# Step plan of the mixers phase: how a unit's selected-branch steps are interleaved with the look-ahead work

A Trainium2 kernel in raw Bass, reviewed for correctness before it was run.

## The reference

~~~python
import numpy as np
import jax
import jax.numpy as jnp
from jax import lax
D_MODEL = 1024
BATCH = 1
SEQ = 2048
DEPTH = 1
HEAD_DIM = 64
RET_WIDTH = D_MODEL // 4
RET_HEADS = RET_WIDTH // HEAD_DIM
RET_CHUNK = 128
CONV_WIDTH = D_MODEL // 4
CONV_K = 3
NSA_WIDTH = D_MODEL // 2
NSA_HEADS = NSA_WIDTH // HEAD_DIM
NSA_KV_GROUPS = 2
NSA_HPG = NSA_HEADS // NSA_KV_GROUPS
NSA_KV_WIDTH = NSA_KV_GROUPS * HEAD_DIM
CMP_LEN = 32
CMP_STRIDE = 16
SLC_LEN = 64
SLC_TOPK = 8
SLC_QBLOCK = 32
WIN_LEN = 256
WIN_QBLOCK = 128
MIX_WIDTH = RET_WIDTH + CONV_WIDTH + NSA_WIDTH
D_FF = 4 * D_MODEL
XPOS_BASE = 10000.0
EPS = 1e-6
NEG_INF = -1e30
FORCE_BONUS = 1e4
IN_WIDTHS = (RET_WIDTH,) * 4 + (CONV_WIDTH,) * 3 + (NSA_WIDTH,) + (NSA_KV_WIDTH,) * 6 + (3 * NSA_HEADS,)
IN_WIDTH = sum(IN_WIDTHS)
kernel_name = 'hybrid_retnet_shortconv_nsa_block'
def rms_norm(x, gain=None):
    xf = x.astype(jnp.float32)
    y = xf * lax.rsqrt(jnp.mean(xf * xf, axis=-1, keepdims=True) + EPS)
    if gain is not None:
        y = y * gain.astype(jnp.float32)
    return y.astype(x.dtype)
def masked_softmax(scores, mask):
    s = jnp.where(mask, scores.astype(jnp.float32), NEG_INF)
    p = jnp.exp(s - jnp.max(s, axis=-1, keepdims=True)) * mask
    return p / jnp.maximum(jnp.sum(p, axis=-1, keepdims=True), 1e-30)
def xpos_rotate(x, cos, sin):
    x1 = x[..., 0::2]
    x2 = x[..., 1::2]
    rot = jnp.stack((-x2, x1), axis=-1).reshape(x.shape)
    return x * cos + rot * sin
def retention(q, k, v, g):
    b, s, _ = q.shape
    h, d, c = RET_HEADS, HEAD_DIM, RET_CHUNK
    n = s // c
    pos = jnp.arange(s, dtype=jnp.float32)
    inv_freq = 1.0 / (XPOS_BASE ** jnp.linspace(0.0, 1.0, d // 2, dtype=jnp.float32))
    ang = jnp.repeat(pos[:, None] * inv_freq[None, :], 2, axis=-1)[:, None, :]
    cos = jnp.cos(ang).astype(q.dtype)
    sin = jnp.sin(ang).astype(q.dtype)
    qh = xpos_rotate(q.reshape(b, s, h, d), cos, sin)
    kh = xpos_rotate(k.reshape(b, s, h, d), cos, sin) * (d ** -0.5)
    def to_chunks(t):
        return t.reshape(b, n, c, h, d).transpose(0, 3, 1, 2, 4)
    qc, kc, vc = to_chunks(qh), to_chunks(kh), to_chunks(v.reshape(b, s, h, d))
    log_gamma = jnp.log(1.0 - 2.0 ** (-5.0 - jnp.arange(h, dtype=jnp.float32)))
    idx = jnp.arange(c, dtype=jnp.float32)
    rel = idx[:, None] - idx[None, :]
    intra_decay = jnp.where(rel >= 0, jnp.exp(log_gamma[:, None, None] * jnp.maximum(rel, 0.0)), 0.0)
    scores = jnp.einsum('bhncd,bhnmd->bhncm', qc, kc) * intra_decay[:, None]
    intra = jnp.einsum('bhncm,bhnmd->bhncd', scores, vc)
    k_decay = jnp.exp(log_gamma[:, None] * (c - 1.0 - idx))[:, None, :, None]
    q_decay = jnp.exp(log_gamma[:, None] * (idx + 1.0))[:, None, :, None]
    chunk_decay = jnp.exp(log_gamma * c)[:, None, None]
    kv = jnp.einsum('bhncd,bhnce->nbhde', kc * k_decay, vc)
    def step(state, kv_n):
        return state * chunk_decay + kv_n, state
    _, prev = lax.scan(step, jnp.zeros(kv.shape[1:], kv.dtype), kv)
    cross = jnp.einsum('bhncd,nbhde->bhnce', qc * q_decay, prev)
    o = (intra + cross).transpose(0, 2, 3, 1, 4).reshape(b, s, h, d)
    o = rms_norm(o).reshape(b, s, h * d)
    return (jax.nn.silu(g) * o).astype(q.dtype)
def short_conv(b_gate, c_gate, h_in, conv_w):
    u = c_gate * h_in
    y = lax.conv_general_dilated(u, conv_w[:, None, :].astype(u.dtype), window_strides=(1,),
                                 padding=[(CONV_K - 1, 0)], dimension_numbers=('NWC', 'WIO', 'NWC'),
                                 feature_group_count=u.shape[-1])
    return b_gate * y
def nsa(q, k_c, v_c, k_s, v_s, k_w, v_w, gate_logits, q_gain, k_gain,
        pe_k, w1_k, w2_k, pe_v, w1_v, w2_v):
    b, s, _ = q.shape
    G, hpg, d = NSA_KV_GROUPS, NSA_HPG, HEAD_DIM
    qh = rms_norm(q.reshape(b, s, G, hpg, d), q_gain) * (d ** -0.5)
    qh = qh.transpose(0, 2, 3, 1, 4)
    t_pos = jnp.arange(s)
    def kv_heads(t):
        return t.reshape(b, s, G, d)
    n_cmp = (s - CMP_LEN) // CMP_STRIDE + 1
    win_idx = np.arange(n_cmp)[:, None] * CMP_STRIDE + np.arange(CMP_LEN)[None, :]
    def compress(t, pe, w1, w2):
        blocks = kv_heads(t)[:, win_idx] + pe[None, None, :, None, :]
        flat = blocks.transpose(0, 1, 3, 2, 4).reshape(b, n_cmp, G, CMP_LEN * d)
        return jax.nn.silu(flat @ w1) @ w2
    k_cmp = rms_norm(compress(k_c, pe_k, w1_k, w2_k), k_gain)
    v_cmp = compress(v_c, pe_v, w1_v, w2_v)
    cmp_end = jnp.arange(n_cmp) * CMP_STRIDE + CMP_LEN - 1
    cmp_mask = cmp_end[None, :] <= t_pos[:, None]
    p_cmp = masked_softmax(jnp.einsum('bghsd,bngd->bghsn', qh, k_cmp), cmp_mask)
    o_cmp = jnp.einsum('bghsn,bngd->bghsd', p_cmp.astype(v_cmp.dtype), v_cmp)
    n_slc = s // SLC_LEN
    n_sel = min(SLC_TOPK, n_slc)
    cs = np.arange(n_cmp)[:, None] * CMP_STRIDE
    ss = np.arange(n_slc)[None, :] * SLC_LEN
    overlap = np.clip(np.minimum(cs + CMP_LEN, ss + SLC_LEN) - np.maximum(cs, ss), 0, None)
    overlap = jnp.asarray(overlap.astype(np.float32) / CMP_LEN)
    imp = jnp.einsum('bghsn,nj->bgsj', p_cmp, overlap)
    t_blk = t_pos // SLC_LEN
    j = jnp.arange(n_slc)
    eligible = j[None, :] <= t_blk[:, None]
    forced = (j[None, :] == 0) | (j[None, :] == t_blk[:, None]) | (j[None, :] == t_blk[:, None] - 1)
    sel_score = jnp.where(eligible, imp + FORCE_BONUS * forced, -1.0)
    _, sel_idx = lax.top_k(sel_score, n_sel)
    ks_blk = rms_norm(kv_heads(k_s), k_gain).transpose(0, 2, 1, 3).reshape(b, G, n_slc, SLC_LEN, d)
    vs_blk = kv_heads(v_s).transpose(0, 2, 1, 3).reshape(b, G, n_slc, SLC_LEN, d)
    gather = jax.vmap(jax.vmap(lambda blocks, ix: blocks[ix]))
    nq = s // SLC_QBLOCK
    n_keys = n_sel * SLC_LEN
    q_sw = qh.reshape(b, G, hpg, nq, SLC_QBLOCK, d).transpose(3, 0, 1, 2, 4, 5)
    idx_sw = sel_idx.reshape(b, G, nq, SLC_QBLOCK, n_sel).transpose(2, 0, 1, 3, 4)
    def sel_block(args):
        q_b, idx_b, blk = args
        t = blk * SLC_QBLOCK + jnp.arange(SLC_QBLOCK)
        k_g = gather(ks_blk, idx_b).reshape(b, G, SLC_QBLOCK, n_keys, d)
        v_g = gather(vs_blk, idx_b).reshape(b, G, SLC_QBLOCK, n_keys, d)
        key_pos = (idx_b[..., None] * SLC_LEN + jnp.arange(SLC_LEN)).reshape(b, G, SLC_QBLOCK, n_keys)
        mask = (key_pos <= t[:, None])[:, :, None]
        p = masked_softmax(jnp.einsum('bghqd,bgqkd->bghqk', q_b, k_g), mask)
        return jnp.einsum('bghqk,bgqkd->bghqd', p.astype(v_g.dtype), v_g)
    o_slc = lax.map(sel_block, (q_sw, idx_sw, jnp.arange(nq)))
    o_slc = o_slc.transpose(1, 2, 3, 0, 4, 5).reshape(b, G, hpg, s, d)
    nb = s // WIN_QBLOCK
    nw = WIN_LEN // WIN_QBLOCK
    def band(t):
        tp = jnp.pad(t.transpose(0, 2, 1, 3), ((0, 0), (0, 0), (WIN_LEN, 0), (0, 0)))
        tp = tp.reshape(b, G, nb + nw, WIN_QBLOCK, d)
        return jnp.concatenate([tp[:, :, i:i + nb] for i in range(nw + 1)], axis=3)
    kw_band = band(rms_norm(kv_heads(k_w), k_gain))
    vw_band = band(kv_heads(v_w))
    q_win = qh.reshape(b, G, hpg, nb, WIN_QBLOCK, d)
    qpos = jnp.arange(nb)[:, None] * WIN_QBLOCK + jnp.arange(WIN_QBLOCK)[None, :]
    kpos = jnp.arange(nb)[:, None] * WIN_QBLOCK - WIN_LEN + jnp.arange((nw + 1) * WIN_QBLOCK)[None, :]
    kp = kpos[:, None, :]
    qp = qpos[:, :, None]
    win_mask = (kp <= qp) & (kp > qp - WIN_LEN) & (kp >= 0)
    p_win = masked_softmax(jnp.einsum('bghiqd,bgikd->bghiqk', q_win, kw_band), win_mask)
    o_win = jnp.einsum('bghiqk,bgikd->bghiqd', p_win.astype(vw_band.dtype), vw_band).reshape(b, G, hpg, s, d)
    gates = jax.nn.sigmoid(gate_logits.astype(jnp.float32)).reshape(b, s, NSA_HEADS, 3).astype(q.dtype)
    def to_bshd(o):
        return o.transpose(0, 3, 1, 2, 4).reshape(b, s, NSA_HEADS, d)
    o = (gates[..., 0:1] * to_bshd(o_cmp) + gates[..., 1:2] * to_bshd(o_slc)
         + gates[..., 2:3] * to_bshd(o_win))
    return o.reshape(b, s, NSA_WIDTH)
def setup_inputs(seed: int = 0) -> dict:
    key = jax.random.key(seed)
    ks = jax.random.split(key, 18)
    f32 = jnp.float32
    def nrm(k, shape, scale):
        return jax.random.normal(k, shape, f32) * scale
    return {
        'x': nrm(ks[0], (BATCH, SEQ, D_MODEL), 1.0),
        'norm_mix': 1.0 + nrm(ks[1], (DEPTH, D_MODEL), 0.05),
        'w_in': nrm(ks[2], (DEPTH, D_MODEL, IN_WIDTH), D_MODEL ** -0.5),
        'conv_w': nrm(ks[3], (DEPTH, CONV_K, CONV_WIDTH), CONV_K ** -0.5),
        'nsa_q_norm': 1.0 + nrm(ks[4], (DEPTH, HEAD_DIM), 0.05),
        'nsa_k_norm': 1.0 + nrm(ks[5], (DEPTH, HEAD_DIM), 0.05),
        'cmp_pe_k': nrm(ks[6], (DEPTH, CMP_LEN, HEAD_DIM), 0.1),
        'cmp_w1_k': nrm(ks[7], (DEPTH, CMP_LEN * HEAD_DIM, HEAD_DIM), (CMP_LEN * HEAD_DIM) ** -0.5),
        'cmp_w2_k': nrm(ks[8], (DEPTH, HEAD_DIM, HEAD_DIM), HEAD_DIM ** -0.5),
        'cmp_pe_v': nrm(ks[9], (DEPTH, CMP_LEN, HEAD_DIM), 0.1),
        'cmp_w1_v': nrm(ks[10], (DEPTH, CMP_LEN * HEAD_DIM, HEAD_DIM), (CMP_LEN * HEAD_DIM) ** -0.5),
        'cmp_w2_v': nrm(ks[11], (DEPTH, HEAD_DIM, HEAD_DIM), HEAD_DIM ** -0.5),
        'w_out': nrm(ks[12], (DEPTH, MIX_WIDTH, D_MODEL), MIX_WIDTH ** -0.5),
        'norm_mlp': 1.0 + nrm(ks[13], (DEPTH, D_MODEL), 0.05),
        'w_up': nrm(ks[14], (DEPTH, D_MODEL, D_FF), D_MODEL ** -0.5),
        'w_down': nrm(ks[15], (DEPTH, D_FF, D_MODEL), D_FF ** -0.5),
    }
def reference(x, norm_mix, w_in, conv_w, nsa_q_norm, nsa_k_norm, cmp_pe_k, cmp_w1_k, cmp_w2_k,
              cmp_pe_v, cmp_w1_v, cmp_w2_v, w_out, norm_mlp, w_up, w_down):
    split_points = [int(v) for v in np.cumsum(IN_WIDTHS)[:-1]]
    for l in range(DEPTH):
        h = rms_norm(x, norm_mix[l])
        z = jnp.einsum('bsd,de->bse', h, w_in[l])
        (r_q, r_k, r_v, r_g, c_b, c_c, c_h, n_q, n_kc, n_vc, n_ks, n_vs, n_kw, n_vw, n_g) = jnp.split(
            z, split_points, axis=-1)
        y_ret = retention(r_q, r_k, r_v, r_g)
        y_conv = short_conv(c_b, c_c, c_h, conv_w[l])
        y_nsa = nsa(n_q, n_kc, n_vc, n_ks, n_vs, n_kw, n_vw, n_g, nsa_q_norm[l], nsa_k_norm[l],
                    cmp_pe_k[l], cmp_w1_k[l], cmp_w2_k[l], cmp_pe_v[l], cmp_w1_v[l], cmp_w2_v[l])
        mixed = jnp.concatenate([y_ret, y_conv, y_nsa], axis=-1)
        x = x + jnp.einsum('bse,ed->bsd', mixed, w_out[l])
        h = rms_norm(x, norm_mlp[l])
        x = x + jnp.einsum('bsf,fd->bsd', jnp.square(jax.nn.relu(jnp.einsum('bsd,df->bsf', h, w_up[l]))), w_down[l])
    return x
_drawn_inputs = setup_inputs
def setup_inputs(seed=0):
    import zlib
    import numpy as np
    out = dict(_drawn_inputs(seed))
    spreads = {}
    factors = {'nsa_q_norm': 8.0, 'nsa_k_norm': 8.0, 'cmp_pe_k': 8.0, 'cmp_pe_v': 3.375}
    for name, (base, spread) in spreads.items():
        noise = np.random.default_rng([zlib.crc32(name.encode()), seed]).standard_normal(out[name].shape)
        drawn = base * np.exp(spread * noise) if base else spread * noise
        out[name] = jnp.asarray(drawn.astype(out[name].dtype))
    for name, factor in factors.items():
        out[name] = (out[name] * factor).astype(out[name].dtype)
    return out
~~~

## The kernel before

This version deadlocked:

~~~text
DeadlockException: Deadlock detected!
simulate(): machine quiescent with 13 timeline(s) still parked — deadlock:
  core 0 I-12705: parked on SemWait { wait: SyncWait { sync_type: semaphore, id: 178, ant_name: Some("mix_score_read"), wait_mode: sem_ge_imm, wait_value: Some(83), wait_reg: None }, receive_overhead_ns: 12 }
  core 0 I-4432: parked on SemWait { wait: SyncWait { sync_type: semaphore, id: 191, ant_name: Some("mix_nsa_mixed"), wait_mode: sem_ge_imm, wait_value: Some(10), wait_reg: None }, receive_overhead_ns: 0 }
  core 0 I-4891: parked on SemWait { wait: SyncWait { sync_type: semaphore, id: 168, ant_name: Some("mix_o_ready"), wait_mode: sem_ge_imm, wait_value: Some(7), wait_reg: None }, receive_overhead_ns: 35 }
  core 0 I-4893: parked on DeviceAcquire { device: Engine { engine: Pool, component: WAIT_STAGE }, role: OTHER, parts: DeviceParts { mask: 65535, mode: 0 } }
  core 0 I-4895: parked on DeviceAcquire { device: Engine { engine: Pool, component: WAIT_STAGE }, role: OTHER, parts: DeviceParts { mask: 65535, mode: 0 } }
  core 0 I-4897: parked on DeviceAcquire { device: Engine { engine: Pool, component: WAIT_STAGE }, role: OTHER, parts: DeviceParts { mask: 65535, mode: 0 } }
  core 0 I-4899: parked on DeviceAcquire { device: Engine { engine: Pool, component: WAIT_STAGE }, role: OTHER, parts: DeviceParts { mask: 65535, mode: 0 } }
[cut]
~~~

Parts that the change does not touch are left out, as marked.

~~~python
from contextlib import ExitStack
import numpy as np
import concourse.bass as bass
from concourse import mybir
ALU = mybir.AluOpType
ACT = mybir.ActivationFunctionType
F32 = mybir.dt.float32
F32R = mybir.dt.float32r
BF16 = mybir.dt.bfloat16
AX_X = mybir.AxisListType.X
P = 128
BANK = 512
EPS = 1e-6
class Space:
    def __init__(self, nc, stack, phase):
        self.nc, self.stack, self.phase = nc, stack, phase
    def sb(self, name, shape, dt=F32):
        return self.stack.enter_context(self.nc.sbuf_tensor(f"{self.phase}_{name}", shape, dt))
    def ps(self, name, shape, dt=F32):
        return self.stack.enter_context(self.nc.psum_tensor(f"{self.phase}_{name}", shape, dt))
    def sem(self, name):
        return self.stack.enter_context(self.nc.semaphore(f"{self.phase}_{name}"))
    def sems(self, name, n):
        return [self.sem(f"{name}{i}") for i in range(n)]
def projection_phase(nc, x, norm_mix, w_in, identity, z):
    S, D = x.shape
    N = w_in.shape[1]
    KT = D // P
    HALVES = 2
    TT = S // P // HALVES
    NB = 9
    BW = N // NB
    RING = 3
    GB = D // BANK
    ZR = 4
    XR = 4
    assert HALVES == 2 and NB // RING == 3
    assert BW * NB == N and BW % 2 == 0 and NB % RING == 0 and TT % ZR == 0
    with ExitStack() as stack:
# ... lines 40 to 78 left out
        def _(sp):
            AHEAD = RING - 1
# ... lines 81 to 290 left out
MASKED = -1e30
HEAD = 64
RET_HEADS = 4
GROUPS = 2
HPG = 4
NSA_HEADS = GROUPS * HPG
STRIDE, CMP_LEN, SLC_LEN, TOPK = 16, 32, 64, 8
RQ, RK, RV, RG = 0, 256, 512, 768
CB_, CC, CH = 1024, 1280, 1536
NQ = 1792
NKC, NVC, NKS, NVS, NKW, NVW = 2304, 2432, 2560, 2688, 2816, 2944
NG = 3072
WIN_TILES = 256 // P + 1
WR = WIN_TILES + 1
QR = 3
MAX_ROW = 96
VROWS = HEAD + 2
BLOCK_ROWS = 64
# ... lines 309 to 329 left out
def compress_phase(nc, z, weights, conv_w, q_gain, k_gain, tables, consts, keys_a, keys_b, values):
    S = z.shape[0]
    NT = S // P
    NBLK = S // SLC_LEN
    NW = (S - CMP_LEN) // STRIDE + 1
    KINDS = 2
    with ExitStack() as stack:
# ... lines 337 to 380 left out
        packT = m.sem("packT")
        out_a = m.sem("keys_a_set")
        dve_done = m.sem("dve_done")
        pool_done = m.sem("pool_done")
        block = stack.enter_context(nc.Block())
        TOTAL = 16 * KINDS * 3 * GROUPS
        CONSTS = 8
        @block.sync
        def _(sp):
            sp.dma_start(ident[:, :], tables["identity"]).then_inc(ident_in, 16)
            sp.dma_start(kv[:, :, :], z[:, NKC:NKC + KINDS * P].rearrange("(t p) c -> p t c", p=P)).then_inc(kv_in, 16)
            sp.wait_ge(cleared, 1)
            for j, (pe_, w1_, w2_) in enumerate(weights):
                for g in range(GROUPS):
                    rows = slice(g * HEAD, (g + 1) * HEAD)
                    sp.dma_start(w1[rows, j, :, rows], w1_.rearrange("(l d) e -> d l e", d=HEAD)).then_inc(loaded, 16)
                    sp.dma_start(w2[rows, j, rows], w2_).then_inc(loaded, 16)
                    sp.dma_start(pe_rows[0:CMP_LEN, j, g, :], pe_).then_inc(loaded, 16)
            sp.dma_start(block_rows[BLOCK_ROWS:BLOCK_ROWS + NBLK, :], tables["block_rows"]).then_inc(consts_in, 16)
            sp.dma_start(consts.decay[:, :, :], tables["decay"]).then_inc(consts_in, 16)
            sp.dma_start(consts.row_decay[:, :, :], tables["row_decay"]).then_inc(consts_in, 16)
            for k in range(3):
                sp.dma_start(consts.conv_taps[:, k, :], conv_w[k].partition_broadcast(P)).then_inc(consts_in, 16)
            sp.dma_start(consts.q_gains[:, :], q_gain.partition_broadcast(P)).then_inc(consts_in, 16)
            sp.dma_start(consts.k_gains[:, :], k_gain.partition_broadcast(P)).then_inc(consts_in, 16)
            sp.wait_ge(values_cleared, 1)
            for g in range(GROUPS):
                sp.dma_start(values[:, g, HEAD:], tables["overlap"]).then_inc(overlap_in, 16)
            sp.wait_ge(overlap_in, 16 * GROUPS)
            sp.wait_ge(consts_in, 16 * CONSTS)
        @block.gpsimd
        def _(pool):
            link = chain(pool, pool_done)
            def mask(tensor, pattern, base, channel):
                link(nc.gpsimd.memset(tensor[:, :], 0.0))
                link(nc.gpsimd.affine_select(out=tensor[:, :], in_=tensor[:, :], compare_op=ALU.is_ge,
                                             fill=MASKED, base=base, pattern=pattern,
                                             channel_multiplier=channel))
            link(nc.gpsimd.memset(values[:, :, :], 0.0))
            link(nc.gpsimd.memset(pack[:, :, :], 0.0))
            nc.gpsimd.memset(neg_half[:, :], -0.5).then_inc(values_cleared, 1)
            pool.wait_ge(values_cleared, 1)
            link(nc.gpsimd.memset(consts.kz[:, :, :], 0.0))
            link(nc.gpsimd.memset(consts.zk[:, :, :], 0.0))
            link(nc.gpsimd.memset(consts.ones[:, :].bitcast(F32), 1.0))
            link(nc.gpsimd.memset(consts.v_s[:, :, :, HEAD:], 1.0))
            link(nc.gpsimd.memset(consts.v_w[:, :, :, HEAD:], 1.0))
            for t in (consts.qa_w, consts.qa_s):
                link(nc.gpsimd.memset(t[64:, :, :, :].bitcast(F32), 0.0))
            link(nc.gpsimd.memset(consts.ka_w[64:, :, :].bitcast(F32), 0.0))
            for t in (consts.ka_w, consts.ka_s):
                link(nc.gpsimd.memset(t[MAX_ROW:MAX_ROW + 1, :, :].bitcast(F32), 1.0))
            mask(consts.cmp_mask, [[1, S]], -(CMP_LEN - 1), -STRIDE)
            mask(consts.causal, [[1, P]], 0, -1)
            mask(consts.beyond, [[-1, P]], -1, 1)
            link(nc.gpsimd.memset(consts.ident_bf[:, :], 0.0))
            link(nc.gpsimd.affine_select(out=consts.ident_bf[:, :], in_=consts.ident_bf[:, :],
                                         compare_op=ALU.not_equal, fill=1.0, base=0, pattern=[[-1, P]],
                                         channel_multiplier=1))
            pool.wait_ge(squares, 1)
            link(nc.gpsimd.tensor_scalar(mean[:, :], ssq[:, :], 1.0 / HEAD, EPS, ALU.mult, ALU.add))
            nc.gpsimd.tensor_tensor(rstd[:, :], mean[:, :], neg_half[:, :], ALU.pow).then_inc(powered, 1)
        @block.tensor
        def _(pe):
            pe.wait_ge(ident_in, 16)
            pe.wait_ge(kv_in, 16)
            for q in range(KINDS * NT // 4):
                j, t0 = divmod(4 * q, NT)
                if q == len(banks):
                    pe.wait_ge(copied, 1)
                for t in range(4):
                    mm = nc.tensor.transpose(banks[q % len(banks)][:, t * P:(t + 1) * P],
                                             kv[:, t0 + t, j * P:(j + 1) * P], ident[:, :])
                mm.then_inc(transposed, 1)
            pe.wait_ge(loaded, TOTAL)
            for j in range(KINDS):
                mm = nc.tensor.transpose(bias_ps[:, j * P:(j + 1) * P], pe_rows[:, j, :, :].rearrange("p g d -> p (g d)"),
                                         ident[:, :])
            mm.then_inc(pe_T, 1)
            pe.wait_ge(copied, KINDS * NT // 4)
            for j in range(KINDS):
                for l in range(CMP_LEN):
                    mm = nc.tensor.matmul(banks[1 + j][:, 0:NW], w1[:, j, l, :],
                                          kvT[:, j, l:l + (NW - 1) * STRIDE + 1:STRIDE],
                                          start=l == 0, stop=l == CMP_LEN - 1)
                mm.then_inc(first, 1)
                if j == 0:
                    pe.wait_ge(pe_copied, 1)
                    for kind in range(KINDS):
                        for l in range(CMP_LEN):
                            mm = nc.tensor.matmul(bias_ps[:, 2 * P + kind:2 * P + kind + 1], w1[:, kind, l, :],
                                                  peT[:, kind, l:l + 1], start=l == 0, stop=l == CMP_LEN - 1)
                    mm.then_inc(bias_sum, 1)
            pe.wait_ge(silu_done, 1)
            for j in range(KINDS):
                mm = nc.tensor.matmul(banks[5][0:NW, j * P:(j + 1) * P], act_out[:, j, 0:NW], w2[:, j, :],
                                      start=True, stop=True)
            mm.then_inc(second, 1)
            pe.wait_ge(packed, 1)
            for g in range(GROUPS):
                mm = nc.tensor.transpose(banks[6][:, g * P:(g + 1) * P], pack[:, g, :], ident[:, :])
            mm.then_inc(packT, 1)
        @block.scalar
        def _(act):
            for n in range(KINDS * NT // 4):
                act.wait_ge(transposed, n + 1)
                j, t0 = divmod(4 * n, NT)
                nc.scalar.copy(kvT[:, j, t0 * P:(t0 + 4) * P], banks[n % len(banks)][:, :]).then_inc(copied, 1)
            act.wait_ge(consts_in, 16 * CONSTS)
            for g in range(GROUPS):
                nc.scalar.copy(consts.ka_s[BLOCK_ROWS:BLOCK_ROWS + NBLK, g, :],
                               block_rows[BLOCK_ROWS:BLOCK_ROWS + NBLK, :])
            nc.scalar.mul(consts.q_gains[:, :], consts.q_gains[:, :], HEAD ** -0.5)
            act.wait_ge(bias_set, 1)
            for j in range(KINDS):
                act.wait_ge(first, j + 1)
                nc.scalar.activation(pre[:, j, 0:NW], banks[1 + j][:, 0:NW], ACT.Identity,
                                     bias=bias[:, j:j + 1]).then_inc(biased, 1)
                act.wait_ge(biased, j + 1)
                nc.scalar.activation(den[:, j, 0:NW], pre[:, j, 0:NW], ACT.Exp, scale=-1.0).then_inc(exp_done, 1)
        @block.vector
        def _(dve):
            link = chain(dve, dve_done)
            nc.vector.memset(w1[:, :, :, :], 0.0)
            nc.vector.memset(w2[:, :, :], 0.0)
            nc.vector.memset(pe_rows[:, :, :, :], 0.0).then_inc(cleared, 1)
            dve.wait_ge(pe_T, 1)
            for j in range(KINDS):
                copy = nc.vector.tensor_copy(peT[:, j, :], bias_ps[:, j * P:j * P + CMP_LEN])
            copy.then_inc(pe_copied, 1)
            dve.wait_ge(bias_sum, 1)
            nc.vector.tensor_copy(bias[:, :], bias_ps[:, 2 * P:2 * P + KINDS]).then_inc(bias_set, 1)
            dve.wait_ge(exp_done, KINDS)
            link(nc.vector.tensor_scalar(den[:, :, 0:NW], den[:, :, 0:NW], 1.0, None, ALU.add))
            link(nc.vector.reciprocal(den[:, :, 0:NW], den[:, :, 0:NW]))
            nc.vector.tensor_tensor(act_out[:, :, 0:NW], den[:, :, 0:NW], pre[:, :, 0:NW], ALU.mult)\
                .then_inc(silu_done, 1)
            dve.wait_ge(second, 1)
            dve.wait_ge(values_cleared, 1)
            dve.wait_ge(consts_in, 16 * CONSTS)
            out = banks[5][0:NW, 0:KINDS * GROUPS * HEAD].rearrange("p (j g d) -> p j g d", j=KINDS, g=GROUPS)
            nc.vector.tensor_copy(values[0:NW, :, 0:HEAD], out[:, 1, :, :])
            link(nc.vector.tensor_copy(kc[0:NW, :, :], out[:, 0, :, :]))
            link(nc.vector.memset(ssq[:, :], 1.0))
            link(nc.vector.tensor_tensor(sq[0:NW, :, :], kc[0:NW, :, :], kc[0:NW, :, :], ALU.mult))
            nc.vector.tensor_reduce(ssq[0:NW, :], sq[0:NW, :, :], AX_X, ALU.add).then_inc(squares, 1)
            dve.wait_ge(powered, 1)
            link(nc.vector.tensor_tensor(kc[0:NW, :, :], kc[0:NW, :, :],
                                         rstd[0:NW, :].unsqueeze(2).to_broadcast([NW, GROUPS, HEAD]), ALU.mult))
            link(nc.vector.tensor_tensor(kc[0:NW, :, :], kc[0:NW, :, :],
                                         gain[0:NW, :].unsqueeze(1).to_broadcast([NW, GROUPS, HEAD]), ALU.mult))
            link(nc.vector.tensor_copy(pack[0:NW, :, HEAD:].bitcast(F32R), kc[0:NW, :, :]))
            nc.vector.tensor_tensor(pack[0:NW, :, 0:HEAD].bitcast(F32R), kc[0:NW, :, :], pack[0:NW, :, HEAD:],
                                    ALU.subtract).then_inc(packed, 1)
            dve.wait_ge(packT, 1)
            bank = banks[6][:, 0:GROUPS * P].rearrange("p (g n) -> p g n", g=GROUPS)
            nc.vector.tensor_copy(keys_b[:, :, :], bank)
            link(nc.vector.tensor_copy(keys_a[0:HEAD, :, :], bank[HEAD:P, :, :]))
CMP, SLC, WIN = 0, 1, 2
NBLKS = 32
VCOLS = {CMP: HEAD + NBLKS, WIN: VROWS, SLC: VROWS}
PIECES = ("squares", "fill qq", "sums", "read qq", "gates", "fill kz", "normalise k", "read kz",
          "normalise q", "high", "low", "fill scores", "read scores", "fill output", "read output", "fill k", "read k",
          "fill q0", "read q0", "fill q1", "read q1", "output sums")
FILLS = [piece[5:] for piece in PIECES if piece.startswith("fill")]
DVE_FILLS = ("scores", "output")
def merge(a, b):
    done_a = done_b = 0
    merged = []
    while done_a < len(a) or done_b < len(b):
        if done_b == len(b) or (done_a < len(a) and (2 * done_a + 1) * len(b) <= (2 * done_b + 1) * len(a)):
            merged.append(a[done_a])
            done_a += 1
        else:
            merged.append(b[done_b])
            done_b += 1
    return merged
class Plan:
    def __init__(self, tiles):
        units = tiles * GROUPS
        first = self.front(0) + self.select(0) + self.front(1) + self.selected_maxima(0)
        self.steps = self.prep(0) + merge(first, self.prep(1))
        for u in range(units):
            i, g = divmod(u, GROUPS)
            own = [("scores", u, SLC, 0)]
            for j in range(1, i + 1):
                own += [("scores", u, SLC, j), ("values", u, SLC, j - 1)]
            ahead = []
            if u + 2 < units:
                pieces = self.prep(i + 2) if i + 2 < tiles else []
                half = len(pieces) // GROUPS
                ahead = merge(self.front(u + 2), pieces[g * half:(g + 1) * half])
            self.steps += own[:1]
            if u >= 1:
                self.steps.append(("turn", u - 1, SLC))
            if u + 1 < units:
                self.steps += self.select(u + 1)
                ahead = merge(self.selected_maxima(u + 1), ahead)
            if u >= 1:
                self.steps.append(("post", u - 1, SLC))
            self.steps += own[1:5] + merge(own[5:], ahead) + [("values", u, SLC, i), ("lift", u, SLC)]
        self.steps += [("turn", units - 1, SLC), ("post", units - 1, SLC)]
        self.scores_n = {}
        self.maxima_n = {}
        self.probs_n = {}
        self.values_n = {}
        for s in self.steps:
            if s[0] == "row":
                self.scores_n[s[1], s[2], "row"] = len(self.scores_n)
            elif s[0] == "scores":
                self.scores_n[s[1:]] = len(self.scores_n)
                self.probs_n[s[1:]] = len(self.probs_n)
            elif s[0] == "maximum":
                self.maxima_n[s[1:]] = len(self.maxima_n)
            elif s[0] == "values":
                self.values_n[s[1:]] = len(self.values_n)
        self.probs_by = list(self.probs_n)
    @staticmethod
    def prep(i):
        return [("prep", i, piece) for piece in PIECES]
    @staticmethod
    def max_fills(u, branch):
        i = u // GROUPS
        if branch == SLC:
            return [(h, c) for h in range(HPG) for c in range(i // 4 + 1)]
        return [(h, 0) for h in range(HPG)]
    @staticmethod
    def key_tiles(u, branch):
        i = u // GROUPS
        return [0] if branch == CMP else range(max(0, i - WIN_TILES + 1) if branch == WIN else 0, i + 1)
    def selected_maxima(self, u):
        return [("maximum", u, SLC, fill) for fill in self.max_fills(u, SLC)] + [("row", u, SLC)]
    @staticmethod
    def select(u):
        return [("select", u), ("selected", u)]
    def front(self, u):
        steps = [("compressed", u)] + [("maximum", u, WIN, fill) for fill in self.max_fills(u, WIN)]
        steps.insert(3, ("weights", u))
        window = list(self.key_tiles(u, WIN))
        steps += [("scores", u, CMP, 0), ("row", u, WIN), ("values", u, CMP, 0), ("post", u, CMP),
                  ("scores", u, WIN, window[0])]
        for a, b in zip(window, window[1:]):
            steps += [("scores", u, WIN, b), ("values", u, WIN, a)]
        return steps + [("values", u, WIN, window[-1]), ("lift", u, WIN), ("turn", u, WIN), ("post", u, WIN)]
def mixers_phase(nc, z, tables, consts, cmp_a, cmp_b, cmp_v, mixed_out):
    S = z.shape[0]
    NT = S // P
    NBLK = S // SLC_LEN
    assert NBLK == NBLKS
    plan = Plan(NT)
    RW = RET_HEADS * HEAD
    CW = CC - CB_
    PR = 5
    SR = 4
    LOADS = 5
    with ExitStack() as stack:
        m = Space(nc, stack, "mix")
        ident, ident_bf, ones = consts.ident, consts.ident_bf, consts.ones
        cmp_mask, causal, beyond = consts.cmp_mask, consts.causal, consts.beyond
        decay, row_decay, conv_taps = consts.decay, consts.row_decay, consts.conv_taps
        q_gains, k_gains = consts.q_gains, consts.k_gains
        kz, zk, v_s, v_w = consts.kz, consts.zk, consts.v_s, consts.v_w
        qa_w, qa_s, ka_s, ka_w = consts.qa_w, consts.qa_s, consts.ka_s, consts.ka_w
        neg_half = m.sb("neg_half", [P, 16])
        zt = m.sb("z", [P, 2, z.shape[1]])
        shifted = m.sb("shifted", [P, 2, 2, 2 * CW])
        rot = m.sb("rot", [P, 2, 2, HEAD])
        sel_table = m.sb("sel_table", [P, SR, 3, NBLK])
        mixed = m.sb("mixed", [P, QR, 2 * RW + NSA_HEADS * HEAD])
        r1 = m.sb("r1", [P, 8, HEAD])
        r2 = m.sb("r2", [P, 8, HEAD])
        qq = m.sb("qq", [P, RET_HEADS, P])
        qqT = m.sb("qqT", [P, RET_HEADS, P])
        kzT = m.sb("kzT", [P, RET_HEADS, P])
        ret_scores = m.sb("ret_scores", [P, RET_HEADS, P])
        state = m.sb("state", [P, RET_HEADS, HEAD])
        o_ret = m.sb("o_ret", [P, RET_HEADS, HEAD])
        o_sq = m.sb("o_sq", [P, RET_HEADS, HEAD])
        o_mean = m.sb("o_mean", [P, RET_HEADS])
        o_ssq = m.sb("o_ssq", [P, RET_HEADS])
        o_rstd = m.sb("o_rstd", [P, RET_HEADS])
        swish = m.sb("swish", [P, QR, RW])
        gates = m.sb("gates", [P, QR, 3 * NSA_HEADS])
        taps = m.sb("taps", [P, 3, CW])
        sq = m.sb("sq", [P, NSA_HEADS + 2 * GROUPS, HEAD])
        ssq = m.sb("ssq", [P, NSA_HEADS + 2 * GROUPS])
        mean = m.sb("mean", [P, NSA_HEADS + 2 * GROUPS])
        rstd = m.sb("rstd", [P, NSA_HEADS + 2 * GROUPS])
        qn = m.sb("qn", [P, NSA_HEADS, HEAD])
        kn = m.sb("kn", [P, 2 * GROUPS, HEAD])
        q_pack = m.sb("q_pack", [P, NSA_HEADS, P])
        k_pack = m.sb("k_pack", [P, 2 * GROUPS, P])
        qb = m.sb("qb", [P, QR, NSA_HEADS, P], F32R)
        kb_s = m.sb("kb_s", [P, GROUPS, S], F32R)
        kb_w = m.sb("kb_w", [P, GROUPS, WR * P], F32R)
        probs = m.sb("probs", [P, PR, HPG * P])
        part_max = m.sb("part_max", [P, HPG, NT // 4])
        top = m.sb("top", [P, 3, HPG])
        neg_max = m.sb("neg_max", [P, 3, HPG])
        diag = {SLC: m.sb("diag_selected", [P, HPG, P], F32R), WIN: m.sb("diag_window", [P, HPG, P], F32R)}
        cmp_weights = m.sb("cmp_weights", [P, HPG, P])
        cmp_sum = m.sb("cmp_sum", [P, HPG])
        den = m.sb("den", [P, HPG])
        weight = m.sb("weight", [P, HPG])
        importance = m.sb("importance", [P, HPG, NBLK])
        sel_score = m.sb("sel_score", [P, NBLK])
        best = m.sb("best", [P, TOPK])
        chosen = m.sb("chosen", [P, NBLK])
        selection = m.sb("selection", [P, P])
        weighted = m.sb("weighted", [P, HPG, HEAD])
        lifted = {SLC: m.sb("lifted_selected", [P, HPG * P]), WIN: m.sb("lifted_window", [P, HPG * P])}
        score_ps = [m.ps(f"score{b}", [P, BANK]) for b in range(2)]
        maxima_ps = [m.ps(f"maxima{b}", [P, BANK]) for b in range(2)]
        selected_ps = [m.ps(f"selected{b}", [P, BANK]) for b in range(2)]
        front_ps = m.ps("front", [P, BANK])
        prep_ps = m.ps("prep", [P, BANK])
        cleared = m.sem("cleared")
        tile_in = m.sems("tile_in", 2)
        mixed_stored = m.sems("mixed_stored", QR)
        v_ready = m.sem("v_ready")
        rot_ready = m.sem("rot_ready")
        squared = m.sem("squared")
        exps_ready = m.sem("exps_ready")
        ssq_ready = m.sem("ssq_ready")
        gates_ready = m.sem("gates_ready")
        rstd_ready = m.sem("rstd_ready")
        normed = m.sem("normed")
        high_ready = m.sem("high_ready")
        packs_ready = m.sem("packs_ready")
        prep_sum = m.sem("prep_sum")
        prep_read_act = m.sem("prep_read_act")
        prep_read_dve = m.sem("prep_read_dve")
        o_ready = m.sem("o_ready")
        o_squared = m.sem("o_squared")
        o_ssq_ready = m.sem("o_ssq_ready")
        pool_mixed = m.sem("pool_mixed")
        compressed_sum = m.sem("compressed_sum")
        cmp_max_ready = m.sem("cmp_max_ready")
        cmp_weighted = m.sem("cmp_weighted")
        diag_ready = {SLC: m.sem("diag_selected_ready"), WIN: m.sem("diag_window_ready")}
        score_sum = m.sem("score_sum")
        score_read = m.sem("score_read")
        maxima_sum = m.sem("maxima_sum")
        maxima_read = m.sem("maxima_read")
        probs_used = m.sem("probs_used")
        front_read = m.sem("front_read")
        selected_read = m.sem("selected_read")
        lift_done = {SLC: m.sem("lift_selected_done"), WIN: m.sem("lift_window_done")}
        turn_sum = {SLC: m.sem("turn_selected_sum"), WIN: m.sem("turn_window_sum")}
        sel_ready = m.sem("sel_ready")
        select_sum = m.sem("select_sum")
        rows_set = m.sem("rows_set")
        nsa_mixed = m.sem("nsa_mixed")
        dve_done = m.sem("dve_done")
        pool_done = m.sem("pool_done")
        block = stack.enter_context(nc.Block())
        def tile_loaded(eng, i):
            eng.wait_ge(tile_in[i % 2], 16 * LOADS * (i // 2 + 1))
        def fill_n(i, name):
            return len(FILLS) * i + FILLS.index(name)
        def prep_read(eng, i, name):
            mine, sem = (True, prep_read_dve) if name in DVE_FILLS else (False, prep_read_act)
            same = [f for f in FILLS if (f in DVE_FILLS) == mine]
            eng.wait_ge(sem, len(same) * i + same.index(name) + 1)
        def last_use(eng, u, branch):
            eng.wait_ge(probs_used, plan.values_n[u, branch, plan.key_tiles(u, branch)[-1]] + 1)
        @block.sync
        def _(sp):
            def load(i):
                b, rows = i % 2, slice(i * P, (i + 1) * P)
                if i >= 2:
                    sp.wait_ge(pool_mixed, i - 1)
                    sp.wait_ge(packs_ready, i - 1)
                    sp.wait_ge(gates_ready, i - 1)
                    sp.wait_ge(exps_ready, i - 1)
                    sp.wait_ge(prep_sum, fill_n(i - 2, "output") + 1)
                if i >= SR:
                    sp.wait_ge(sel_ready, GROUPS * (i - SR + 1))
                sp.dma_start(zt[:, b, :], z[rows, :]).then_inc(tile_in[b], 16)
                if i == 0:
                    sp.wait_ge(cleared, 1)
                for s in (1, 2):
                    cut = s if i == 0 else 0
                    sp.dma_start(shifted[cut:, b, s - 1, :], z[i * P - s + cut:(i + 1) * P - s, CC:CC + 2 * CW])\
                        .then_inc(tile_in[b], 16)
                sp.dma_start(rot[:, b, :, :], tables["rotation"][rows, :, :]).then_inc(tile_in[b], 16)
                sp.dma_start(sel_table[:, i % SR, :, :], tables["selection"][rows, :, :]).then_inc(tile_in[b], 16)
            for i in range(3):
                load(i)
            for i in range(NT):
                if i + 3 < NT:
                    load(i + 3)
                sp.wait_ge(pool_mixed, i + 1)
                sp.wait_ge(nsa_mixed, GROUPS * (i + 1))
                sp.dma_start(mixed_out[i * P:(i + 1) * P, :], mixed[:, i % QR, :]).then_inc(mixed_stored[i % QR], 16)
            for b in range(QR):
                sp.wait_ge(mixed_stored[b], 16 * len(range(b, NT, QR)))
        @block.gpsimd
        def _(pool):
            link = chain(pool, pool_done)
            link(nc.gpsimd.memset(shifted[0:2, 0, :, :], 0.0))
# ... lines 782 to 840 left out
        def _(act):
            for step in plan.steps:
                kind, u = step[0], step[1]
                if kind == "prep":
# ... lines 845 to 884 left out
                    elif piece in ("read q0", "read q1"):
                        name = piece[5:]
                        act.wait_ge(prep_sum, fill_n(i, name) + 1)
                        if i >= QR:
                            last_use(act, GROUPS * (i - QR) + GROUPS - 1, SLC)
                        bank = prep_ps[:, :].rearrange("p (h c) -> p h c", h=HPG)
                        g = FILLS.index(name) - FILLS.index("q0")
# ... lines 892 to 895 left out
                elif kind == "weights":
# ... lines 897 to 903 left out
                    exp.then_inc(cmp_weighted, 1)
                elif kind == "lift":
                    branch = step[2]
                    last_use(act, u, branch)
                    if u >= 1:
                        act.wait_ge(turn_sum[branch], u)
                    bank = selected_ps[u % 2] if branch == SLC else front_ps
                    nc.scalar.copy(lifted[branch][0:VROWS, :], bank[0:VROWS, :]).then_inc(lift_done[branch], 1)
                elif kind == "row":
                    branch = step[2]
                    n = plan.scores_n[u, branch, "row"]
                    qr, g = u // GROUPS % QR, u % GROUPS
                    q = qa_s if branch == SLC else qa_w
                    act.wait_ge(score_sum, n + 1)
                    nc.scalar.copy(q[MAX_ROW:MAX_ROW + 1, qr, g * HPG:(g + 1) * HPG, :],
# ... lines 919 to 931 left out
        def _(dve):
# ... lines 933 to 936 left out
            def maxima_done(u, branch):
# ... lines 938 to 941 left out
                nc.vector.tensor_tensor(diag[branch][:, :, :], ident[:, :].unsqueeze(1).to_broadcast([P, HPG, P]),
                                        bc(neg_max[:, branch, :], P), ALU.mult).then_inc(diag_ready[branch], 1)
            for step in plan.steps:
                kind, u = step[0], step[1]
                if kind == "prep":
# ... lines 947 to 1013 left out
                elif kind == "maximum":
# ... lines 1015 to 1022 left out
                    if (h, c) == plan.max_fills(u, branch)[-1]:
                        dve.wait_ge(maxima_read, n + 1)
                        if branch == SLC:
                            link(nc.vector.tensor_reduce(top[:, SLC, :], part_max[:, :, 0:c + 1], AX_X, ALU.max))
                        maxima_done(u, branch)
                elif kind == "selected":
# ... lines 1029 to 1033 left out
                elif kind == "post":
# ... lines 1035 to 1039 left out
                    else:
                        dve.wait_ge(turn_sum[branch], u + 1)
                    out = (selected_ps[u % 2] if branch == SLC else front_ps)[:, 0:HPG * VCOLS[branch]]\
                        .rearrange("p (h c) -> p h c", h=HPG)
                    dst = mixed[:, qr, 2 * RW + g * HPG * HEAD:2 * RW + (g + 1) * HPG * HEAD]\
# ... lines 1045 to 1071 left out
                    else:
                        read, count = (selected_read, u + 1) if branch == SLC else (front_read, 2 * u + 2)
                        link(nc.vector.tensor_scalar(den[:, :], out[:, :, HEAD], 1e-30, None, ALU.max))
                        link(nc.vector.reciprocal(den[:, :], den[:, :]))
# ... lines 1076 to 1079 left out
                        add = nc.vector.tensor_tensor(dst, dst, weighted[:, :, :], ALU.add)
                        if branch == SLC:
                            add.then_inc(nsa_mixed, 1)
                            dve.wait_ge(nsa_mixed, u + 1)
# ... lines 1084 to 1086 left out
        def _(pe):
            pe.wait_ge(cleared, 1)
            for step in plan.steps:
                kind, u = step[0], step[1]
                i, g = divmod(u, GROUPS)
# ... lines 1092 to 1139 left out
                elif kind == "maximum":
# ... lines 1141 to 1157 left out
                    else:
                        if (h, c) == (0, 0):
                            pe.wait_ge(rows_set, u + 1)
                        keys = min(4, i + 1 - 4 * c) * P
                        own = i // 4 == c
                        mm = nc.tensor.matmul(bank[:, 0:keys], qa_s[0:96, qr, g * HPG + h, :],
                                              ka_s[0:96, g, 4 * c * P:4 * c * P + keys],
                                              start=True, stop=not own, skip_group_check=True)
                        if own:
                            mm = nc.tensor.matmul(bank[:, keys - P:keys], causal[:, :], ident_bf[:, :],
                                                  start=False, stop=True, skip_group_check=True)
# ... lines 1169 to 1181 left out
                elif kind == "scores":
# ... lines 1183 to 1208 left out
                    mm.then_inc(score_sum, 1)
                elif kind == "values":
                    branch, j = step[2:]
                    n, p = plan.scores_n[u, branch, j], plan.probs_n[u, branch, j]
                    tiles = plan.key_tiles(u, branch)
                    pe.wait_ge(score_read, n + 1)
                    if j == tiles[0]:
                        if branch == SLC and u >= 2:
                            pe.wait_ge(selected_read, u - 1)
                        elif branch == CMP:
# ... lines 1219 to 1221 left out
                    if branch != CMP:
                        pe.wait_ge(v_ready, 2 * (j + 1))
                    v = {CMP: cmp_v[:, g, :], WIN: v_w[:, j % WR, g, :], SLC: v_s[:, j, g, :]}[branch]
                    if branch == CMP:
                        out = front_ps[:, 0:HPG * VCOLS[CMP]].rearrange("p (h c) -> p h c", h=HPG)
# ... lines 1227 to 1229 left out
                    else:
                        bank = selected_ps[u % 2] if branch == SLC else front_ps
                        mm = nc.tensor.matmul(bank[0:VROWS, :], v, probs[:, p % PR, :],
                                              start=j == tiles[0], stop=j == tiles[-1])
                    mm.then_inc(probs_used, 1)
                elif kind == "turn":
                    branch = step[2]
                    pe.wait_ge(lift_done[branch], u + 1)
                    bank = selected_ps[u % 2] if branch == SLC else front_ps
                    for h in range(HPG):
                        mm = nc.tensor.transpose(bank[:, h * VROWS:(h + 1) * VROWS],
# ... lines 1241 to 1243 left out
def output_phase(nc, mixed, x, w_out, identity, x2):
    S, D = x.shape
    M = mixed.shape[1]
    KT = M // P
    NT = S // P
    CB = D // BANK
    GB = M // BANK
# ... lines 1251 to 1408 left out
def mlp_phase(nc, x2, norm_mlp, w_up, w_down, identity, out):
    S, D = x2.shape
    FF = w_up.shape[1]
    KT = D // P
    T = BANK
    TT = T // P
    GROUPS = S // T
    FB = 2 * P
    FT = FB // P
    NB = FF // FB
    CB = D // BANK
    GB = D // BANK
    SUMS = TT * CB
    AR = 4
    with ExitStack() as stack:
# ... lines 1424 to 1476 left out
        def _(sp):
# ... lines 1478 to 1486 left out
            AHEAD = 3
# ... lines 1488 to 1751 left out
def build_layer(nc, a, out):
    _, S, D = a["x"].shape
    N = a["w_in"].shape[2]
    x = a["x"][0]
    z = nc.dram_tensor("z_scratch", (S, N), F32, kind="Internal").ap()
    mixed = nc.dram_tensor("mixed_scratch", (S, a["w_out"].shape[1]), F32, kind="Internal").ap()
    x2 = nc.dram_tensor("x2_scratch", (S, D), F32, kind="Internal").ap()
# ... lines 1759 to 1772 left out
def kernel(**inputs):
# ... lines 1774 to 1779 left out
    aps = {name: nc.dram_tensor(f"in_{name}", a.shape, mybir.dt.from_np(a.dtype), kind="ExternalInput").ap()
           for name, a in arrays.items()}
    out = nc.dram_tensor("result", arrays["x"].shape, F32, kind="ExternalOutput").ap()
# ... lines 1783 to 1786 left out
~~~

## The change

The mixers phase drives PE, ScalarE and VectorE from one static list of steps, so that they can overlap one unit's selected attention with the next units' maxima, window and compressed work. The change puts the unit's last selected `values` step and its `lift` inside the proportional merge with the look-ahead list, where before they came after it. Selected-branch probabilities are then consumed earlier and more evenly. The five-slot `probs` ring should turn over without an old slot waiting on the end of the look-ahead work.

~~~diff
--- before.py
+++ after.py
@@ -577,9 +577,9 @@
                 self.steps += self.select(u + 1)
                 ahead = merge(self.selected_maxima(u + 1), ahead)
             if u >= 1:
                 self.steps.append(("post", u - 1, SLC))
-            self.steps += own[1:5] + merge(own[5:], ahead) + [("values", u, SLC, i), ("lift", u, SLC)]
+            self.steps += own[1:5] + merge(own[5:] + [("values", u, SLC, i), ("lift", u, SLC)], ahead)
         self.steps += [("turn", units - 1, SLC), ("post", units - 1, SLC)]
         self.scores_n = {}
         self.maxima_n = {}
         self.probs_n = {}
~~~

## The check

The check is the build for the chip, then a run in the instruction-level simulator with its race detector on. The run must end, and the outputs must be finite and agree with the reference within bounds. The ways it can end:

A. it passes
B. a data race: two accesses to the same memory (SBUF, PSUM or DRAM) that nothing orders, a PSUM bank conflict among them
C. a semaphore race: a wait that different increments can meet, or an increment or clear that is not ordered with a wait and can change what the wait sees
D. deadlock or hang: instructions wait on each other for ever, whether the build finds the cycle, the simulator stops, or the run times out
E. NaN or inf turns up in an output or on the way
F. wrong values: finite, but they differ from the reference by more than the check allows
G. a read of memory that was never written or still holds another tile's data, or an access out of bounds
H. the build refuses the kernel: no space, an operand or instruction that the hardware rules do not allow, or a check of the builder such as low-precision accumulation
I. the chip stops the program with an error

## The review, before the run

**Cause of the earlier stop.** Score numbers run to 83 after unit 8, so `score_read >= 83` is the wait of a `values` step on n=82. In unit 8 (tile 4) that is the third window key tile, W2.

The old merge set 4 own steps against 39 look-ahead steps. s3 went before look-ahead step 5 and v3 before step 34. The look-ahead has CMP at 13, W0, W1 and W2 scores at 21, 24 and 27, and W2's values at 31.

Probability order was s0 s1 s2 s3 CMP W0 s4 W1 W2. With `PR = 5`, W2 reuses s3's slot. ScalarE needed v3, while PE stood at W2's values ahead of v3. That is a real cycle, and it matches the message.

**New order, unit 8.** Six own steps against 39 give s3<3, v2<10, s4<16, v3<23, v4<29, lift<36 (each placed before that look-ahead step). The order becomes s3 CMP s4 W0 W1 W2. W2 still reuses s3's slot, but v3 now comes before W0's values.

**Other units, same test (`values` of p before `scores` of p+5):**
- Tiles 0–2: only v_i and lift enter the merge. v_i is placed earlier than before. Safe.
- Tile 3: v2<13 or 15 and v3<22 or 24. Safe in both units.
- Tile 5: W2 reuses s4's slot. v4 lands directly before step 27, which is W2's scores. This is the tightest case, but it holds.
- Tile 6: s3→W1, s4→s6, CMP→W2 are all satisfied.
- Tile 7: the odd unit has 43 look-ahead steps because `max_fills` grows at tile 8. s5→W2 needs v5<27, and W2 is at 30. Safe.
- Tiles 8–13: between s_j and v_j lie one own score and at most three look-ahead scores. Safe.
- Tile 14 (no prep, 26 against 36): W0 at 19, its values at 23, and the fifth later score at 26. Safe.
- Tile 15: no front work, and the last unit merges with an empty list, which `done_b == len(b)` handles.

**Other orderings touched by the move:**
- `lift` waits `last_use(act, u, branch)`, rebuilt from the new `values_n`, and `turn_sum[branch] >= u`. `turn(u-1)` stands earlier in the same unit. Backward only.
- `lifted[SLC]` is overwritten only after that same turn wait. PE reads it after `lift_done`.
- `selected_ps[u % 2]`: first values wait `selected_read >= u - 1`, and post(u-2) ran in unit u-1. The visible look-ahead steps use score, maxima, front or prep banks, so an earlier lift meets no new PSUM neighbour.
- Score banks alternate by n, which is recomputed in plan order, so a reader always precedes the next writer.
- `read q0`/`read q1` wait on the last SLC values of tile i-3, in an earlier unit. The window rings (`WR` = 4) likewise depend on earlier units.
- `mixed` ring: storing tile i-1 needs post(2i-1), which comes at the head of unit 2i, before prep(i+2).
- SP's `load(i + 3)` waits on tile i+1's pieces, already planned. No new cycle.

**Semaphore counts.** No step is added or removed, so `probs_used`, `score_read`, `lift_done` and `nsa_mixed` keep their totals. PE, ScalarE and VectorE still walk the same list in order, and each visible wait of theirs names an earlier step or the same step.

**Numerics and initialisation.** The accumulation order within each branch is unchanged (v0…v_i, start on first, stop on last). No shape, dtype or region changes.

**Least trusted place.** The `probs` slot wait in ScalarE's `scores` branch is not shown. The old stop fits only a wait that maps p-5 through `probs_by` to its values number, so that reading is adopted. Beyond it, tiles after 4 and the output and MLP phases were not reached by the previous run, so an older fault there could still appear.

Chances: A 77%, B 6%, C 2%, D 7%, E 1%, F 4%, G 2%, H 1%, I 0%.

Forecast: A.

## The result

The version passed the check. It also gave the right result on a Trainium2 chip.

## Why

Two runs differ in one line of `Plan`. The version with `merge(own[5:], ahead) + [("values", u, SLC, i), ("lift", u, SLC)]` deadlocked. The version that merges all of them with `ahead` passed. The order of steps is therefore what decides.

**The earlier stop, counted.** Rows and scores share one numbering. The prelude takes 7 numbers. Units 0 to 7 take 6, 6, 8, 8, 9, 9, 10 and 10, so unit 8 owns 73 to 83. The old order in unit 8 was s0 s1 s2 s3 CMP row W0 s4 W1 W2 row, so W2 is n = 82. Its `pe.wait_ge(score_read, n + 1)` is the parked `wait_value: Some(83)`.

Without the rows, W2 is the fifth probability after s3, and with `PR = 5` it takes s3's slot. In PE's list, W2's values stood at look-ahead step 31 and v3 only before step 34. PE, at W2's values, waited for ScalarE to read W2. ScalarE, at W2, needed the slot that v3 frees, and v3 lay behind PE's own wait. The parked `mix_nsa_mixed` wait for 10 fits too: in `GROUPS * (i + 1)` it is the store of tile 4, which needs unit 9's post.

**Why the new order holds there.** Six own steps are spread over 39, which puts v3 before step 23. W2's scores are at 27 and its values at 31, so PE runs v3, which frees s3's slot, before it issues W2's scores and before it blocks on W2's values.

**The closest other place.** In tile 5, W2 takes s4's slot, and v4 lands directly before step 27, W2's scores. A spread that put v4 after W2's values at 31 would have brought the same cycle back (not run).

**The earlier lift.** `last_use(act, u, branch)` waits for v_i, which stands before `lift` in the plan and needs no ScalarE step after `lift`. `act.wait_ge(turn_sum[branch], u)` protects `lifted[SLC]`, and turn u-1 stands at the head of the same unit. The reader, turn u, waits on `pe.wait_ge(lift_done[branch], u + 1)`.

**`selected_ps`.** Only the order of a unit's own later steps against `ahead` changed. Turn and post of u-1 and select of u+1 still precede them. Turn and post of u still come in the next unit, or at the end of the list for the last unit. `pe.wait_ge(selected_read, u - 1)` still guards reuse of the bank.

**Counts and values.** `scores_n`, `probs_n` and `values_n` are rebuilt from the final list that the engines walk. No step is added, so totals agree. The selected and window branches still accumulate from `start=j == tiles[0]` to `stop=j == tiles[-1]` in the same order, and the compressed branch has one `values` step per unit.

**Not settled.** ScalarE's slot wait is in omitted lines; its form is inferred from the stop. No run isolates the closeness in tile 5 or tries another `PR`. The earlier run stopped in unit 8, so for later units only the passing run speaks.

## On a chip

This version also gave the right result on a Trainium2 chip, so nothing is left open for that run. In general, the Trainium skill's page "PSUM — Partial Sum Buffer" says that the accumulate bits persist from earlier kernels and that same-bank, same-quadrant collisions depend on overlap in time. This rests on that page; no run above tests it.

## The review in hindsight

The forecast was right. The deciding step was rebuilding the old order of unit 8 and matching it to the tool message: "`score_read >= 83` is the wait of a `values` step on n=82", then "W2 still reuses s3's slot, but v3 now comes before W0's values". A recount of the numbering and of the merge positions in tiles 4 to 6 gives the same figures. The review also said openly that the ScalarE slot wait was inferred.

One test was stricter than the machine needs. The review asked that the `values` of p precede the `scores` of p+5 and called tile 5 "the tightest case". PE's score matmul does not itself touch the probability slot. The cycle needs PE to block, before it frees the slot, on something that ScalarE does at or after that point, such as W2's values at step 31. The strict test also rules out this cycle, so the conclusion stands, but tile 5 has some more room than the review implies.

The `nsa_mixed` wait for 10 was unused corroboration.

## What to carry to other kernels

When several engines walk one static step list and share a ring, write out the ring order for each shape of trip and check that the step freeing slot p stands, on the consuming engine, before any step that blocks, directly or through another engine, on the refill p + ring size or on later work of the engine that does the refill. Moving or re-spacing steps changes which entries share a slot, so recount every trip size and not only the one that stopped. Number the steps from the final list, and match a parked wait value to its step before choosing a repair.
